# A change to a kernel

A Trainium2 kernel in Tile for eight cores. Each change is traced through the code before it is run; then its result is given, and at the end why.

## The inputs

From the reference program:

~~~python
D_MODEL = 1024
BATCH = 1
SEQ = 512
DEPTH = 2
GRID_W = 64
CTX_LEN = 256
MIX_WIDTH = D_MODEL
RET_WIDTH = MIX_WIDTH // 2
RET_HEADS = 8
RET_HEAD_DIM = RET_WIDTH // RET_HEADS
FOURIER_WIDTH = MIX_WIDTH // 4
FOURIER_GROUPS = 4
CONV_WIDTH = MIX_WIDTH // 4
CONV_GROUPS = 4
CHUNK = 128
ROPE_BASE = 10000.0
FFN_HIDDEN = ((8 * D_MODEL // 3 + 127) // 128) * 128
EPS = 1e-6
Q0 = 0
K0 = Q0 + RET_WIDTH
V0 = K0 + RET_WIDTH
G0 = V0 + RET_WIDTH
F0 = G0 + RET_WIDTH
CB0 = F0 + FOURIER_WIDTH
CC0 = CB0 + CONV_WIDTH
CH0 = CC0 + CONV_WIDTH
IN_WIDTH = CH0 + CONV_WIDTH
kernel_name = 'hybrid_retention_fourier_shortconv_dit'
_drawn_inputs = setup_float32
def setup_float32(seed: int = 0) -> dict:
    key = jax.random.key(0)
    ks = jax.random.split(key, 14)
    f32 = jnp.float32
    def nrm(k, shape, scale):
        return jax.random.normal(k, shape, f32) * scale
    base = np.log(2.0 ** (5.0 + np.arange(RET_HEADS)) - 1.0).astype(np.float32)
    return {
        'x': nrm(ks[0], (BATCH, SEQ, D_MODEL), 1.0),
        'c': nrm(ks[1], (BATCH, D_MODEL), 1.0),
        'ctx': nrm(ks[2], (BATCH, CTX_LEN, D_MODEL), 1.0),
        'c_ctx': nrm(ks[3], (D_MODEL,), 1.0),
        'w_mod': nrm(ks[4], (DEPTH, D_MODEL, 6 * D_MODEL), D_MODEL ** -0.5),
        'b_mod': nrm(ks[5], (DEPTH, 6 * D_MODEL), 0.02),
        'w_in': nrm(ks[6], (DEPTH, D_MODEL, IN_WIDTH), D_MODEL ** -0.5),
        'ret_decay_logit': jnp.asarray(base) + nrm(ks[7], (DEPTH, 2, RET_HEADS), 0.1),
        'mix_conv_w': nrm(ks[8], (DEPTH, 3, CONV_WIDTH), 3 ** -0.5),
        'w_out': nrm(ks[9], (DEPTH, MIX_WIDTH, D_MODEL), MIX_WIDTH ** -0.5),
        'ffn_w_up': nrm(ks[10], (DEPTH, D_MODEL, 2 * FFN_HIDDEN), D_MODEL ** -0.5),
        'ffn_conv_w': nrm(ks[11], (DEPTH, 3, 2 * FFN_HIDDEN), 3 ** -0.5),
        'ffn_w_down': nrm(ks[12], (DEPTH, FFN_HIDDEN, D_MODEL), FFN_HIDDEN ** -0.5),
        'final_norm_g': 1.0 + nrm(ks[13], (D_MODEL,), 0.05),
    }
def setup_float32(seed=0):
    import zlib
    import numpy as np
    out = dict(_drawn_inputs(seed))
    spreads = {}
    factors = {}
    for name, (base, spread) in spreads.items():
        noise = np.random.default_rng([zlib.crc32(name.encode()), seed]).standard_normal(out[name].shape)
        drawn = base * np.exp(spread * noise) if base else spread * noise
        out[name] = __import__('jax').numpy.asarray(drawn.astype(out[name].dtype))
    for name, factor in factors.items():
        out[name] = (out[name] * factor).astype(out[name].dtype)
    return out
def setup_inputs():
    return {k: jnp.asarray(v).astype(jnp.bfloat16) for k, v in setup_float32(0).items()}
~~~

## The kernel

This version passes the check below. Parts that the changes do not touch are left out, as marked.

~~~python
import numpy as np
import ml_dtypes
import concourse.bass as bass
from concourse import mybir
F32 = mybir.dt.float32
BF = mybir.dt.bfloat16
ALU = mybir.AluOpType
ACTF = mybir.ActivationFunctionType
AXES = ("core_a", "core_b", "hbm")
GROUPS = [list(range(8))]
EPS = 1e-6
HP = 352
PS = (128, 128, 96)
def input_shard_spec():
    return {
        "c": (None, AXES),
        "c_ctx": (AXES,),
        "w_mod": (None, AXES, None),
        "ret_decay_logit": (None, None, AXES),
        "mix_conv_w": (None, None, AXES),
        "ffn_w_down": (None, AXES, None),
    }
def _bf(a):
    return np.ascontiguousarray(a.astype(ml_dtypes.bfloat16))
def _tables():
# ... lines 26 to 29 left out
    dft = np.stack([np.cos(ae), -np.sin(ae), np.cos(ao), -np.sin(ao)], axis=1)
    dft = dft.reshape(2, 128, 4, 256).transpose(1, 0, 2, 3)
# ... lines 32 to 40 left out
    cos = np.tile(np.cos(ang), (4, 1))
# ... lines 42 to 49 left out
def kernel(tc, ins, outs):
# ... lines 51 to 60 left out
    with contextlib.ExitStack() as es:
        es.enter_context(tc.manual_schedule(engines={ET.PE, ET.DVE, ET.Activation, ET.SP}))
        W = es.enter_context(tc.sbuf_pool(name="w", bufs=1))
        X = es.enter_context(tc.sbuf_pool(name="xch", bufs=1))
        T = es.enter_context(tc.sbuf_pool(name="tmp", bufs=2))
        PM = es.enter_context(tc.psum_pool(name="pm", bufs=4))
        PA = es.enter_context(tc.psum_pool(name="pa", bufs=2))
        PT = es.enter_context(tc.psum_pool(name="pt", bufs=1))
        PJ = es.enter_context(tc.psum_pool(name="pj", bufs=1))
        dma = nc.sync.dma_start
        V = nc.vector
        misc = W.tile([128, 256], BF, name="misc")
        cc_raw = W.tile([128, 2], BF, name="cc_raw")
        xnat = W.tile([128, 1024], BF, name="xnat")
        wmc = {}
        def load_wm(l, c):
            t = X.tile([128, 2048], BF, name=f"wm{l}{c}", tag="wm", bufs=3)
            if l:
                V.memset(t[0:1, 0:1], 0.0)
            dma(out=t[:], in_=ins["w_mod"][l, :, c * 2048:(c + 1) * 2048])
            wmc[l, c] = t
        brow = W.tile([96, 128], BF, name="brow")
        dl = W.tile([128, 4], BF, name="dl")
        cwrow = W.tile([6, 2, HP], BF, name="cwrow")
        grow = W.tile([8, 128], BF, name="grow")
        mcw = W.tile([128, 6], BF, name="mcw")
        rope = W.tile([128, 2, 512], BF, name="rope")
        dft = W.tile([128, 2, 4, 256], BF, name="dft")
        chd = W.tile([64, 64], BF, name="chd")
        wi = [W.tile([128, 8, 224], BF, name=f"wi{l}") for l in range(2)]
        wv = [W.tile([128, 8, 192], BF, name=f"wv{l}") for l in range(2)]
        wf = [W.tile([128, 8, 64], BF, name=f"wf{l}") for l in range(2)]
        wo = [W.tile([128, 1024], BF, name=f"wo{l}") for l in range(2)]
        wu = [W.tile([128, 8, 2, HP], BF, name=f"wu{l}") for l in range(2)]
        wd = [W.tile([128, 3, 1024], BF, name=f"wd{l}") for l in range(2)]
# ... lines 96 to 108 left out
        def load_wo(l):
            dma(out=wo[l][0:64, :], in_=ins["w_out"][l, bass.ds(pid * 64, 64), :])
            dma(out=wo[l][96:128, :], in_=ins["w_out"][l, bass.ds(pid * 32 + 512, 32), :])
            dma(out=wo[l][64:96, :], in_=ins["w_out"][l, bass.ds(pid * 32 + 768, 32), :])
        def load_up(l, k):
            src = ins["ffn_w_up"][l].rearrange("(k p) n -> p k n", p=128)
            dma(out=wu[l][:, k:k + 4, 0, :], in_=src[:, k:k + 4, bass.ds(pid * HP, HP)])
            dma(out=wu[l][:, k:k + 4, 1, :], in_=src[:, k:k + 4, bass.ds(pid * HP + 2816, HP)])
        def load_down(l):
            for k in range(3):
                dma(out=wd[l][:PS[k], k, :], in_=ins["ffn_w_down"][l, 128 * k:128 * k + PS[k], :])
# ... lines 120 to 131 left out
        perm = misc[:, 128:256]
        def ag(dst, src, pat, stream):
            with tc.collective(replica_groups=GROUPS, shared_outs=[dst], sems=1, stream=stream) as cc:
                (r,) = cc.sems
                inc = cc.remote_dma_broadcast_einops(dst, src, remote_sem=r, repeat=pat)
                cc.wait_inc(r, inc, acquire=[dst])
        def ag2(dst, src, stream):
            with tc.collective(replica_groups=GROUPS, shared_outs=[dst[:]], sems=1, stream=stream) as cc:
                (r,) = cc.sems
                inc = cc.remote_dma_broadcast_einops(dst[:], src, remote_sem=r, repeat="R (p f) c -> S (R p) f c",
                                                     sizes={"f": 2})
                cc.wait_inc(r, inc, acquire=[dst[:]])
        def a2a(dst, src, stream):
            with tc.collective(replica_groups=GROUPS, shared_outs=[dst], sems=1, stream=stream) as cc:
                (r,) = cc.sems
                inc = cc.remote_dma_broadcast_einops(dst, src, remote_sem=r, rearrange="R p S f -> S p R f")
                cc.wait_inc(r, inc, acquire=[dst])
        BN = "CAB"
        I32 = mybir.dt.int32
        C0, C1, C2 = 0.63541677, -0.04858394, 0.00166861
        SV = float(np.sqrt(C2 * 2.0 ** -64))
        QA = C1 * 2.0 ** -64 / SV
        QB = C0 * 2.0 ** -64
        pend = []
        def tick():
            if pend:
                pend.pop(0)()
        def drain():
            while pend:
                tick()
        def neg_rsqrt(src, n, rows=128):
            xe = T.tile([rows, n], F32, name="rq_x", tag=f"rq_x{n}")
            t = T.tile([rows, n], F32, name="rq_t", tag=f"rq_t{n}")
            w = T.tile([rows, n], F32, name="rq_w", tag=f"rq_w{n}")
            r = T.tile([rows, n], F32, name="rq_r", tag=f"rq_r{n}", bufs=3)
            V.tensor_scalar(out=xe[:], in0=src, scalar1=EPS, scalar2=None, op0=ALU.add)
            tick()
            V.tensor_scalar(out=t[:].bitcast(I32), in0=xe[:].bitcast(I32), scalar1=1, scalar2=-1,
                            op0=ALU.logical_shift_right, op1=ALU.bitwise_xor)
            tick()
            V.scalar_tensor_tensor(out=w[:], in0=t[:], scalar=2.0 ** -64, in1=t[:], op0=ALU.mult, op1=ALU.mult)
            tick()
            V.scalar_tensor_tensor(out=w[:], in0=w[:], scalar=SV * 2.0 ** -64, in1=xe[:], op0=ALU.mult, op1=ALU.mult)
            tick()
            V.scalar_tensor_tensor(out=w[:], in0=w[:], scalar=QA, in1=w[:], op0=ALU.add, op1=ALU.mult)
            tick()
            V.scalar_tensor_tensor(out=r[:], in0=w[:], scalar=QB, in1=t[:], op0=ALU.add, op1=ALU.mult)
            tick()
            return r
        epsb = W.tile([128, 1], F32, name="epsb")
        V.memset(epsb[:], EPS)
        def root_a(src, n, rows=128):
            r = T.tile([rows, n], F32, name="rt", tag=f"rt{n}", bufs=3)
            nc.scalar.activation(r[:], src, ACTF.Sqrt, bias=epsb[:rows])
            return r
        def root(src, n, rows=128):
            r = root_a(src, n, rows)
            V.reciprocal(r[:], r[:])
            return r
        def preload(f):
            nc.scalar.activation(dmy[:], lnb[:] if f == ACTF.Silu else epsb[:], f)
        ones = W.tile([128, 128], BF, name="ones")
        V.memset(ones[:], 1.0 / 1024)
        nid = W.tile([128, 128], F32, name="nid")
        lnb = W.tile([128, 1], F32, name="lnb")
        V.memset(lnb[:], float(np.log(0.125)))
        warm_ = W.tile([128, 512], BF, name="warm")
        V.memset(warm_[:], 0.0)
        dmy = W.tile([128, 1], F32, name="dmy")
        nc.scalar.activation(dmy[:], lnb[:], ACTF.Silu)
        cs = W.tile([128, 2], BF, name="cs")
        nc.scalar.activation(cs[:], cc_raw[:], ACTF.Silu)
        pj = PJ.tile([128, 512], F32, name="pj")
        def warm(n):
            for _ in range(n):
                nc.tensor.matmul(pj[:], lhsT=warm_[:, 0:128], rhs=warm_[:], start=True, stop=True)
        nb = W.tile([128, 96], F32, name="nb")
        mod = [W.tile([128, 48, 2], F32, name=f"mod{l}") for l in range(2)]
        mrc = {}
        def mods_send(l, t0, t1, stream):
            mods_go(l, t0, t1, stream, mods_mm(l, t0, t1))
        def mods_mm(l, t0, t1):
            n = t1 - t0
            if l:
                pm_ = PM.tile([128, n, 2], F32, name="pmod", tag="mm")
            else:
                pm_ = PT.tile([128, n, 2], F32, name="pmod", tag="pt")
            for j in range(n):
                nc.tensor.matmul(pm_[:, j, :], lhsT=wmc[l, (t0 + j) // 16][:, ((t0 + j) % 16) * 128:((t0 + j) % 16 + 1) * 128],
                                 rhs=cs[:], start=True, stop=True)
            return pm_
        def mods_go(l, t0, t1, stream, pm_):
            n = t1 - t0
            snd = X.tile([128, n * 2], F32, name=f"ms{l}_{t0}")
            rcv = X.tile([128, 8, n * 2], F32, name=f"mr{n}", tag="mr")
            V.tensor_copy(snd[:], pm_[:].rearrange("p a b -> p (a b)"))
            ag(rcv[:], snd[:], "R p f -> S p R f", stream)
            mrc[l, t0] = rcv
        def mods_recv(l, t0, t1):
            n = t1 - t0
            m = mod[l][:, t0:t1, :]
            V.tensor_reduce(out=m.rearrange("p a b -> p (a b)"), in_=mrc[l, t0][:].rearrange("p r f -> p f r"),
                            axis=mybir.AxisListType.X, op=ALU.add)
            V.tensor_tensor(out=m, in0=nb[:, l * 48 + t0:l * 48 + t1].unsqueeze(2).to_broadcast([128, n, 2]), in1=m,
                            op=ALU.subtract)
        NU = 896
        dif = X.tile([128, NU], F32, name="dif")
        nc.gpsimd.iota(dif[:], pattern=[[1, NU]], base=-384, channel_multiplier=-1,
                       allow_small_or_imprecise_dtypes=True)
        Gm = [W.tile([128, NU], BF, name=f"G{l}") for l in range(2)]
        Gc = [W.tile([128, 640], BF, name=f"Gc{l}") for l in range(2)]
        def mask_a(l):
            a = X.tile([128, NU], F32, name="ma", bufs=2)
            nc.scalar.activation(a[:], dif[:], ACTF.Copy, scale=ld[:, 2 * l:2 * l + 1])
            return a
        def mask_e(l):
            lf, nlb = ld[:, 2 * l:2 * l + 1], nl[:, 2 * l + 1:2 * l + 2]
            e1 = X.tile([128, 640], BF, name="e1")
            e2 = X.tile([128, 640], BF, name="e2")
            nc.scalar.activation(e1[:], dif[:, 0:640], ACTF.Exp, bias=eb_[:, 2 * l:2 * l + 1], scale=lf)
            nc.scalar.activation(e2[:], dif[:, 0:640], ACTF.Exp, bias=eb_[:, 2 * l + 1:2 * l + 2], scale=nlb)
            nc.gpsimd.tensor_tensor(out=Gc[l][:], in0=e1[:], in1=e2[:], op=ALU.add)
        def mask_min(l, a):
            V.scalar_tensor_tensor(out=a[:], in0=dif[:], scalar=nl[:, 2 * l + 1:2 * l + 2], in1=a[:],
                                   op0=ALU.mult, op1=ALU.min)
        def mask_fin(l, a):
            nc.scalar.activation(Gm[l][:], a[:], ACTF.Exp, bias=lnb[:])
            V.scalar_tensor_tensor(out=Gm[l][:, 384:512], in0=ident, scalar=0.125, in1=Gm[l][:, 384:512],
                                   op0=ALU.mult, op1=ALU.add)
        z = W.tile([128, 4], F32, name="dz")
        za = W.tile([128, 4], F32, name="dza")
        ld = W.tile([128, 4], F32, name="ld")
        V.tensor_scalar(out=z[:], in0=dl[:], scalar1=0.0, scalar2=None, op0=ALU.min)
        V.scalar_tensor_tensor(out=za[:], in0=z[:], scalar=2.0, in1=dl[:], op0=ALU.mult, op1=ALU.subtract)
        nl = W.tile([128, 4], F32, name="nl")
        eb_ = W.tile([128, 4], F32, name="eb_")
        def decay_scalars():
            V.tensor_tensor(out=ld[:], in0=z[:], in1=za[:], op=ALU.subtract)
            V.tensor_scalar(out=nl[:], in0=ld[:], scalar1=-1.0, scalar2=None, op0=ALU.mult)
            for l in range(2):
                V.tensor_scalar(out=eb_[:, 2 * l:2 * l + 1], in0=ld[:, 2 * l:2 * l + 1], scalar1=512.0,
                                scalar2=lnb[:], op0=ALU.mult, op1=ALU.add)
                V.tensor_scalar(out=eb_[:, 2 * l + 1:2 * l + 2], in0=ld[:, 2 * l + 1:2 * l + 2], scalar1=256.0,
                                scalar2=lnb[:], op0=ALU.mult, op1=ALU.add)
        sqn = T.tile([96, 1024], BF, name="sqn", tag="xh", bufs=2)
        msn = T.tile([96, 1], F32, name="msn", bufs=1)
# ... lines 278 to 283 left out
        xh = T.tile([96, 1024], BF, name="xh", tag="xh", bufs=2)
        V.tensor_scalar(out=xh[:], in0=xnat[0:96, :], scalar1=rn[:], scalar2=None, op0=ALU.mult)
        mods_send(0, 0, 16, "M")
        decay_scalars()
        def bt(ap):
            return ap.unsqueeze(2).to_broadcast([128, 8, 32])
        def bk(ap):
            return ap.unsqueeze(1).to_broadcast([128, 8, 32])
        ptx = PM.tile([128, 8, 96], BF, name="ptx", tag="mm")
# ... lines 293 to 295 left out
        def send_x(b):
            hs = X.tile([128, 8, 32], BF, name=f"hs{b}")
            if b == 1:
                nc.scalar.copy(hs[:], ptx[:, :, 32 * b:32 * b + 32])
            else:
                V.tensor_copy(hs[:], ptx[:, :, 32 * b:32 * b + 32])
            hb = X.tile([128, 8, 8, 32], BF, name=f"h{b}")
            ag(hb[:], hs[:], "R p a b -> S p R a b", BN[b])
            xg[b] = hb
# ... lines 305 to 310 left out
        xall = W.tile([128, 3, 8, 32], F32, name="xall")
        xr = [xall[:, b] for b in range(3)]
        xrp = {}
        def load_xr_pe():
            p = PM.tile([128, 8, 96], BF, name="ptr", tag="mm")
            for k in range(8):
                nc.tensor.transpose(p[:, k, :], xnat[0:96, k * 128:(k + 1) * 128], ident[0:96, 0:96])
            xrp[0] = p
        def load_xr_out():
            V.tensor_copy(xall[:].rearrange("p b k t -> p k b t"), xrp[0][:].rearrange("p k (b t) -> p k b t", b=3))
        pb = PT.tile([128, 96], BF, name="pb", tag="pt")
        nc.tensor.transpose(pb[:], brow[:], ident[0:96, 0:96])
        V.tensor_scalar(out=nid[:], in0=ident, scalar1=-1.0, scalar2=None, op0=ALU.mult)
        V.tensor_scalar(out=nb[:], in0=pb[:], scalar1=-1.0, scalar2=None, op0=ALU.mult)
# ... lines 325 to 331 left out
        def prep_wi_t(l):
            p1 = (PA if l else PM).tile([64, 8, 128], BF, name="pwf", tag="pa" if l else "mm")
            for k in range(8):
                nc.tensor.transpose(p1[:, k, :], wf[l][:, k, :], ident)
            return p1
        def prep_wi_a(l):
            prep_wi_c(l, prep_wi_t(l))
        def prep_wi_c(l, p1):
            wfT = T.tile([64, 8, 128], BF, name="wfT", tag="xh", bufs=2)
            V.tensor_copy(wfT[:], p1[:])
            wfT_[l] = wfT
        def prep_wi_b(l):
            p2 = PM.tile([128, 8, 64], F32, name="mm", tag="mm")
            for k in range(8):
                nc.tensor.matmul(p2[:, k, :], lhsT=wfT_[l][:, k, :], rhs=chd[:], start=True, stop=True)
            nc.scalar.copy(wv[l][:, :, 64:128], p2[:])
        hbuf = {}
        psh = W.tile([128, 8, 2], F32, name="psh")
        def modulate(b, na=0, np_=0):
            s = 0 if b > 0 else 1
            hm = X.tile([128, 8, 256], BF, name=f"hm{b}", tag=f"rc{b}")
# ... lines 353 to 362 left out
        def gate(ap, after=None):
            if after is None:
                V.memset(ap, 0.0)
            else:
                V.tensor_copy(ap, after)
        def loads0():
            gate(rope[0:1, 0, 0:1])
            dma(out=rope[:], in_=rope_d[:, :, :])
            load_wm(0, 1)
            load_wm(0, 2)
            cwsrc = ins["ffn_conv_w"].rearrange("l t c -> (l t) c")
            dma(out=cwrow[:, 0, :], in_=cwsrc[:, bass.ds(pid * HP, HP)])
            dma(out=cwrow[:, 1, :], in_=cwsrc[:, bass.ds(pid * HP + 2816, HP)])
            dma(out=dft[:], in_=dft_d[:, :, :, :])
            load_wo(0)
        def loads0_ffn():
            gate(wu[0][0:1, 0, 0, 0:1])
            load_up(0, 0)
            load_up(0, 4)
            for h in range(3):
                load_wm(1, h)
            load_wi(1, 1)
        mcwf = W.tile([128, 6], F32, name="mcwf")
        dg = W.tile([128, 6, 32], BF, name="dg")
        def prep_dg():
            nc.gpsimd.tensor_copy(mcwf[0:32, :], mcw[0:32, :])
            for j in range(6):
                nc.gpsimd.tensor_scalar(out=dg[0:32, j, :], in0=ident[0:32, 0:32], scalar1=mcwf[0:32, j:j + 1],
                                        scalar2=None, op0=ALU.mult)
        rbuf, upre = {}, {}
        racc = {}
        def red_pre(b):
            ps = PA.tile([128, 8, 32], F32, name="psum_r", tag="pa")
            nc.tensor.matmul(ps[:].rearrange("p a b -> p (a b)"), lhsT=nid[:], rhs=xr[b].rearrange("p a b -> p (a b)"),
                             start=True, stop=False)
            racc[b] = ps
        def red_sum(b):
            pre = b in racc
            ps = racc.pop(b) if pre else PA.tile([128, 8, 32], F32, name="psum_r", tag="pa")
            for r in range(8):
                nc.tensor.matmul(ps[:].rearrange("p a b -> p (a b)"), lhsT=ident, rhs=rbuf[b][:, r, :],
                                 start=(r == 0 and not pre), stop=(r == 7))
            return ps, pre
        def red(b, mod_sc):
            red_fin(b, mod_sc, red_sum(b))
        def red_fin(b, mod_sc, acc):
            s = 0 if b > 0 else 1
            ps, pre = acc
            sq = T.tile([128, 8, 32], BF, name="sq", bufs=3)
            u = T.tile([128, 8, 32], F32, name="upre", bufs=3)
# ... lines 413 to 421 left out
        def sc_of(l, which):
            o = 24 * which + 8
            return lambda s: mod[l][:, o:o + 8, s]
        def nrm(b, l, which, fill=None):
            s = 0 if b > 0 else 1
            sq, u, acc = upre[b]
            ps = PT.tile([128, 32], F32, name="pn", tag="pt")
            for k in range(8):
                nc.tensor.matmul(ps[:], lhsT=ones[:], rhs=sq[:, k, :], start=(k == 0), stop=(k == 7))
            direct = (b > 0) == (which == 1)
            rs = root(ps[:], 32) if direct else neg_rsqrt(ps[:], 32)
            if fill:
                fill()
            if acc is not None:
                nc.scalar.mul(xr[b], acc[:], -1.0)
            hs = X.tile([128, 32, 8] if which == 0 else [128, 8, 32], BF, name=f"hs{b}")
            h1 = T.tile([128, 8, 32], F32, name="h1")
            V.tensor_tensor(out=h1[:], in0=u[:], in1=bk(rs[:]), op=ALU.mult)
            nsh = bt(mod[l][:, 24 * which:24 * which + 8, s])
            hv = hs[:].rearrange("p t k -> p k t") if which == 0 else hs[:]
            if direct and acc is None:
                V.scalar_tensor_tensor(out=hv, in0=h1[:], scalar=-1.0, in1=nsh, op0=ALU.mult, op1=ALU.subtract)
            else:
                V.tensor_tensor(out=hv, in0=h1[:], in1=nsh, op=ALU.subtract)
            if which == 0:
                hb = X.tile([128, 8, 32, 8], BF, name=f"h{b}")
                hbuf[b] = hb[:].rearrange("p r t k -> p k (r t)")
            else:
                hb = X.tile([128, 8, 8, 32], BF, name=f"h{b}")
                hbuf[b] = hb[:].rearrange("p r k t -> p k r t")
            ag(hb[:], hs[:], "R p a b -> S p R a b", BN[b])
        def proj_evac(b, l, goff, snd, ps, d, on_dve):
            s = 0 if b > 0 else 1
            if on_dve:
                V.tensor_tensor(out=snd[:, :, d:d + 2, :].rearrange("p s d t -> p d s t"),
                                in0=ps[:].rearrange("p d (s t) -> p d s t", s=8),
                                in1=mod[l][:, goff + d:goff + d + 2, s].unsqueeze(2).unsqueeze(3)
                                .to_broadcast([128, 2, 8, 32]), op=ALU.mult)
            else:
                for i in range(2):
                    nc.scalar.activation(snd[:, :, d + i, :], ps[:, i, :].rearrange("p (s t) -> p s t", s=8),
                                         ACTF.Copy, scale=mod[l][:, goff + d + i, s:s + 1])
        def proj_end(b, snd):
            rc = X.tile([128, 8, 256], BF, name=f"rc{b}")
            a2a(rc[:], snd[:].rearrange("p s d t -> p s (d t)"), BN[b])
            rbuf[b] = rc
        def proj_send(b, l, goff, lhs_fn, rhs_fn, nk):
            snd = X.tile([128, 8, 8, 32], BF, name=f"sd{b}")
            pss = []
            for g, ks in enumerate([range(nk - 1), [nk - 1]]):
                for d in range(0, 8, 2):
                    if g == 0:
                        pss.append(PM.tile([128, 2, 256], F32, name="mm", tag="mm"))
# ... lines 475 to 482 left out
        NB = (256, 512)
        qT = [W.tile([64, n], BF, name=f"qT{i}") for i, n in enumerate(NB)]
        kT = W.tile([64, 768], BF, name="kT")
        vf = W.tile([128, 6, 192], BF, name="vf")
        sg = W.tile([128, 6, 64], BF, name="sg")
        ccb = W.tile([96, 768], BF, name="ccb")
        zp = [W.tile([32, n + 2], BF, name=f"zp{i}") for i, n in enumerate(NB)]
# ... lines 490 to 492 left out
        y = [W.tile([128, n], BF, name=f"y{i}") for i, n in enumerate(NB)]
        def hk(b, k):
            return hbuf[b][:, k]
        qk_ = {}
        def inproj_q(b, l, kv_only=False):
            ps = PM.tile([128, 256], F32, name="mm", tag="mm")
            for k in range(8):
                nc.tensor.matmul(ps[:], lhsT=wi[l][:, k, 0:128], rhs=hk(b, k), start=(k == 0), stop=(k == 7))
            if b == 0:
                if not kv_only:
                    nc.scalar.copy(qT[0][:, :], ps[0:64, :])
                nc.scalar.copy(kT[:, 0:256], ps[64:128, :])
                return None
            qk = T.tile([128, 256], BF, name="qk")
            nc.scalar.copy(qk[:], ps[:])
            return qk
        def inproj_a(b, l, kv_only=False, mid=None, post=None):
            c0 = 256 * b
            qk = qk_.pop(b, None) or inproj_q(b, l, kv_only)
            x0 = 256 * (b - 1)
            if mid:
                mid()
            if not kv_only:
                pc = PM.tile([96, 256], F32, name="mm", tag="mm")
                for k in range(8):
                    nc.tensor.matmul(pc[:], lhsT=wi[l][:, k, 128:224], rhs=hk(b, k), start=(k == 0), stop=(k == 7))
            if post:
                post()
            if b > 0:
                pr = PA.tile([128, 256], F32, name="prope", tag="pa")
                nc.tensor.matmul(pr[:], lhsT=perm, rhs=qk[:], start=True, stop=True)
                ra = T.tile([128, 256], BF, name="ra")
                rb = T.tile([128, 256], BF, name="rb")
                V.tensor_tensor(out=ra[:], in0=qk[:], in1=rope[:, 0, x0:x0 + 256], op=ALU.mult)
                V.tensor_tensor(out=rb[:], in0=pr[:], in1=rope[:, 1, x0:x0 + 256], op=ALU.mult)
                V.tensor_tensor(out=qT[1][:, x0:x0 + 256], in0=ra[0:64, :], in1=rb[0:64, :], op=ALU.add)
                V.tensor_tensor(out=kT[:, c0:c0 + 256], in0=ra[64:128, :], in1=rb[64:128, :], op=ALU.add)
            if not kv_only:
                nc.scalar.copy(ccb[0:32, c0:c0 + 256], pc[0:32, :])
                nc.scalar.copy(ccb[64:96, c0:c0 + 256], pc[64:96, :])
                i, z0 = (0, 0) if b == 0 else (1, 256 * (b - 1))
                V.tensor_tensor(out=zp[i][:, 1 + z0:1 + z0 + 256], in0=pc[32:64, :],
                                in1=ccb[0:32, c0:c0 + 256], op=ALU.mult)
        def inproj_b(b, l, kv_only=False, mid=None):
            nv = 64 if kv_only else 192
            pv = PM.tile([128, 2, 192], F32, name="mm", tag="mm")
            for j in range(2):
                if j and mid:
                    mid()
                for k in range(8):
                    nc.tensor.matmul(pv[:, j, 0:nv], lhsT=hbuf[b][:, k, 128 * j:128 * j + 128], rhs=wv[l][:, k, 0:nv],
                                     start=(k == 0), stop=(k == 7))
            V.tensor_copy(vf[:, 2 * b:2 * b + 2, 0:nv], pv[:, :, 0:nv])
        def inproj(b, l, kv_only=False):
            inproj_a(b, l, kv_only)
            inproj_b(b, l, kv_only)
        def gates(i):
            t0, nt = ((0, 2), (2, 4))[i]
            nc.scalar.activation(sg[:, t0:t0 + nt, :], vf[:, t0:t0 + nt, 128:192], ACTF.Silu)
        sts = {}
        def score(i, l, j, how="dve"):
            n = NB[i]
            ps = PM.tile([128, n], F32, name="mm", tag="mm")
            nc.tensor.matmul(ps[:], lhsT=kT[:, 128 * j:128 * j + 128], rhs=qT[i][:, :], start=True, stop=True)
            jt = j if i == 0 else j - 2
            if i == 1 and j < 2:
                g = Gc[l][:, 128 - 128 * j:128 - 128 * j + n]
            else:
                g = Gm[l][:, 384 - 128 * jt:384 - 128 * jt + n]
            st = T.tile([128, n], BF, name="st", tag=f"st{i}", bufs=6 if i else 2)
            if how == "dve":
                V.tensor_tensor(out=st[:], in0=ps[:], in1=g, op=ALU.mult)
            else:
                sr = T.tile([128, n], BF, name="sr", bufs=3)
                nc.scalar.copy(sr[:], ps[:])
                (nc.gpsimd if how == "pool" else V).tensor_tensor(out=st[:], in0=sr[:], in1=g, op=ALU.mult)
            sts[i, j] = st
        po_, pg_, rr_ = {}, {}, {}
        def ov(i, tiles, first, last, halves=(0, 2)):
            for t0 in halves[:NB[i] // 256]:
                if first:
                    po_[i, t0] = PA.tile([128, 2, 64], F32, name="po", tag="pa")
                po = po_[i, t0]
                for jj, j in enumerate(tiles):
                    for t in range(2):
                        nc.tensor.matmul(po[:, t, :], lhsT=sts[i, j][:, 128 * (t0 + t):128 * (t0 + t) + 128],
                                         rhs=vf[:, j, 0:64], start=(first and jj == 0 and t == 0),
                                         stop=(last and jj == len(tiles) - 1 and t == 1))
        def head_sq(i, t0):
            osq = T.tile([128, 2, 64], F32, name="osq")
            nc.scalar.activation(osq[:], po_[i, t0][:], ACTF.Square, scale=0.125)
            ms = T.tile([128, 2], F32, name="ms", bufs=3)
            V.tensor_reduce(out=ms[:], in_=osq[:], axis=mybir.AxisListType.X, op=ALU.add)
            return ms
        def head_mul(i, t0, rr):
            g0 = t0 if i == 0 else t0 + 2
            pg = T.tile([128, 2, 64], BF, name="pg")
            V.tensor_tensor(out=pg[:], in0=po_[i, t0][:], in1=sg[:, g0:g0 + 2, :], op=ALU.mult)
            V.reciprocal(rr[:], rr[:])
            yn = T.tile([128, 2, 64], BF, name="yn", bufs=3)
            for t in range(2):
                V.tensor_scalar(out=yn[:, t, :], in0=pg[:, t, :], scalar1=rr[:, t:t + 1], scalar2=None, op0=ALU.mult)
            rr_[i, t0] = yn
        def head_norm(i, t0=0):
            ms = head_sq(i, t0)
            head_mul(i, t0, root_a(ms[:], 2))
        def head_out(i, t0=0):
            py = PM.tile([64, 2, 128], BF, name="mm", tag="mm")
            for t in range(2):
                nc.tensor.transpose(py[:, t, :], rr_[i, t0][:, t, :], ident)
            nc.scalar.mul(y[i][0:64, 128 * t0:128 * t0 + 256], py[:].rearrange("p a b -> p (a b)"), 1.0)
        def mconv(i, l):
            n = NB[i]
            c0 = 0 if i == 0 else 256
            pc = PM.tile([128, n], F32, name="mm", tag="mm")
            for t in range(3):
                nc.tensor.matmul(pc[64:96, :], lhsT=dg[0:32, 3 * l + t, :], rhs=zp[i][:, t:t + n],
                                 start=(t == 0), stop=(t == 2), tile_position=(0, 64))
            return pc
        def mconv_out(i, pc):
            n = NB[i]
            c0 = 0 if i == 0 else 256
            V.tensor_tensor(out=y[i][64:96, :], in0=pc[64:96, :], in1=ccb[64:96, c0:c0 + n], op=ALU.mult)
        fs_ = {}
        def four_prep():
            fs = T.tile([128, 2, 2, 64], BF, name="fs", bufs=1)
            V.tensor_tensor(out=fs[:, 0], in0=vf[:, 2:4, 64:128], in1=vf[:, 4:6, 64:128], op=ALU.add)
            V.tensor_tensor(out=fs[:, 1], in0=vf[:, 2:4, 64:128], in1=vf[:, 4:6, 64:128], op=ALU.subtract)
            fs_[0] = fs
        def four(i):
            if i == 0:
                pf = PT.tile([128, 256], F32, name="pf", tag="pt")
                for k in range(4):
                    kt, cs_ = divmod(k, 2)
                    nc.tensor.matmul(pf[96:128, :], lhsT=vf[:, kt, 64 + 32 * cs_:96 + 32 * cs_], rhs=dft[:, kt, cs_, :],
                                     start=(k == 0), stop=(k == 3), tile_position=(0, 96))
                nc.scalar.mul(y[0][96:128, :], pf[96:128, :], 1.0 / 16)
            else:
                fs = fs_[0]
                pf = PT.tile([128, 2, 256], F32, name="pf", tag="pt")
                for eo in range(2):
                    for k in range(4):
                        kt, cs_ = divmod(k, 2)
                        nc.tensor.matmul(pf[96:128, eo, :], lhsT=fs[:, eo, kt, 32 * cs_:32 * cs_ + 32],
                                         rhs=dft[:, kt, 2 * eo + cs_, :], start=(k == 0), stop=(k == 3),
                                         tile_position=(0, 96))
                fs_[1] = pf
        def four_out():
            nc.scalar.mul(y[1][96:128, :].rearrange("p (s e) -> p e s", e=2), fs_[1][96:128, :, :], 512.0 ** -0.5)
        wsnd = {}
        def wout(b, l, ds=(0, 2, 4, 6), engs=(0, 1, 0, 1)):
            i, z0 = (0, 0) if b == 0 else (1, 256 * (b - 1))
            if ds[0] == 0:
                wsnd[b] = X.tile([128, 8, 8, 32], BF, name=f"sd{b}")
            for d, e in zip(ds, engs):
                ps = PM.tile([128, 2, 256], F32, name="mm", tag="mm")
                for j in range(2):
                    nc.tensor.matmul(ps[:, j, :], lhsT=wo[l][:, (d + j) * 128:(d + j) * 128 + 128],
                                     rhs=y[i][:, z0:z0 + 256], start=True, stop=True)
                proj_evac(b, l, 16, wsnd[b], ps, d, e)
            if ds[-1] == 6:
                proj_end(b, wsnd[b])
        def finish_mix(l, tiles, first):
            ov(1, tiles, first, True, (0,))
            head_norm(1)
            four_out()
            pc = mconv(1, l)
            ov(1, tiles, first, True, (2,))
            mconv_out(1, pc)
            ms = head_sq(1, 2)
            warm(1)
            head_out(1)
            rt = root_a(ms[:], 2)
            head_mul(1, 2, rt)
            warm(1)
            wout(1, l)
            red_pre(1)
            head_out(1, 2)
            if l == 0:
                score(0, 0, 0)
                score(0, 0, 1)
                four(0)
            else:
                warm(1)
            wout(2, l)
            if l == 0:
                mconv_out(0, mconv(0, 0))
        cw = W.tile([128, 3, 2, 6], F32, name="cw")
        dcv = W.tile([128, 2, 3, 3, 128], BF, name="dcv")
        def prep_dcv(l):
            for p in range(1 if l else 0, 3):
                for t in range(3):
                    V.tensor_scalar(out=dcv[:PS[p], l, p, t, 0:PS[p]], in0=ident[:PS[p], :PS[p]],
                                    scalar1=cw[:PS[p], p, 1, 3 * l + t:3 * l + t + 1], scalar2=None, op0=ALU.mult)
        def prep_cw():
            pc = PT.tile([128, 3, 2, 6], BF, name="pcw", tag="pt")
            for k in range(3):
                for v in range(2):
                    nc.tensor.transpose(pc[:PS[k], k, v, :], cwrow[:, v, 128 * k:128 * k + PS[k]], ident[0:6, 0:6])
            V.tensor_copy(cw[:, 0:2], pc[:, 0:2])
            V.tensor_copy(cw[:96, 2], pc[:96, 2])
        ub = [W.tile([128, 3, 2, n + 2], BF, name=f"ub{i}") for i, n in enumerate(NB)]
        for i, n in enumerate(NB):
            nc.gpsimd.memset(ub[i][:, :, :, 0:1], 0.0)
            nc.gpsimd.memset(ub[i][:, :, :, n + 1:n + 2], 0.0)
        aT = [W.tile([128, 3, n], BF, name=f"aT{i}") for i, n in enumerate(NB)]
        def up(b, l, p, mid=None):
            i, z0 = (0, 0) if b == 0 else (1, 256 * (b - 1))
            m = PS[p]
            ps = PM.tile([128, 2, 256], F32, name="mm", tag="mm")
            for v in range(2):
                if v and mid:
                    mid()
                for k in range(8):
                    nc.tensor.matmul(ps[:m, v, :], lhsT=wu[l][:, k, v, 128 * p:128 * p + m], rhs=hk(b, k),
                                     start=(k == 0), stop=(k == 7))
            nc.scalar.copy(ub[i][:m, p, :, 1 + z0:1 + z0 + 256], ps[:m])
        cvs = {}
        def fconv_mid(b, l, p, on_pe):
            i = 0 if b == 0 else 1
            t0, t1 = ((0, 256), (0, 255), (255, 512))[b]
            m = PS[p]
            cv = T.tile([128, 2, 258], BF, name="cv", bufs=3)
            for v in ((0,) if on_pe else (1, 0)):
                nc.scalar.activation(cv[:m, v, 0:t1 - t0], ub[i][:m, p, v, t0 + 1:t1 + 1], ACTF.Copy,
                                     scale=cw[:m, p, v, 3 * l + 1:3 * l + 2])
            cvs[b, p] = (cv, on_pe)
        def fconv(b, l, p):
# ... lines 721 to 725 left out
            sl = T.tile([128, 258], BF, name="sl")
            if on_pe:
                pg = PA.tile([128, 257], F32, name="pgc", tag="pa")
# ... lines 729 to 731 left out
            def tap(t, v):
                V.scalar_tensor_tensor(out=cv[:m, v, 0:n], in0=ub[i][:m, p, v, t0 + t:t1 + t],
                                       scalar=cw[:m, p, v, 3 * l + t:3 * l + t + 1], in1=cv[:m, v, 0:n],
                                       op0=ALU.mult, op1=ALU.add)
            def fin():
                nc.scalar.activation(sl[:m, 0:n], pg[:m, 0:n] if on_pe else cv[:m, 1, 0:n], ACTF.Silu)
                V.tensor_tensor(out=aT[i][:m, p, t0:t1], in0=cv[:m, 0, 0:n], in1=sl[:m, 0:n], op=ALU.mult)
            return [lambda t=t, v=v: tap(t, v) for v in ((0,) if on_pe else (1, 0)) for t in (0, 2)] + [fin]
        def fconv_all(b, l, p):
            for f in fconv(b, l, p):
                f()
        def down(b, l):
            i, z0 = (0, 0) if b == 0 else (1, 256 * (b - 1))
            proj_send(b, l, 40, lambda k, d: wd[l][:PS[k], k, d * 128:d * 128 + 128],
                      lambda k: aT[i][:PS[k], k, z0:z0 + 256], 3)
        mods_recv(0, 0, 16)
        V.tensor_scalar(out=psh[:], in0=mod[0][:, 0:8, :], scalar1=-1.0, scalar2=None, op0=ALU.mult)
        load_xr_pe()
        load_xr_out()
        warm(5)
        modulate(0, 2)
        loads0()
        modulate(1, 2)
        inproj_a(0, 0, post=lambda: prep_wi_a(0))
        modulate(2, 3)
        inproj_a(1, 0, mid=lambda: prep_wi_b(0))
        a1 = mask_a(1)
        mask_e(1)
# ... lines 760 to 769 left out
        inproj_b(2, 0)
        preload(ACTF.Silu)
        four_prep()
        score(1, 0, 2, "pool")
        score(1, 0, 3)
        score(1, 0, 4, "pool")
        score(1, 0, 5)
        score(1, 0, 0, "act")
        score(1, 0, 1)
        mods_recv(0, 16, 48)
        gates(1)
        gates(0)
        preload(ACTF.Sqrt)
        four(1)
        finish_mix(0, (2, 3, 5, 1, 0, 4), True)
        red(1, sc_of(0, 1))
        ov(0, (0, 1), True, True)
        ctx = {}
        def fill_mix():
            ctx["ms"] = head_sq(0, 0)
            ctx["rr"] = root_a(ctx["ms"][:], 2)
        nrm(1, 0, 1, fill_mix)
        gate(wv[1][0:1, 0, 0:1])
        load_wi(1, 2)
        gate(wd[0][0:1, 0, 0:1])
        load_down(0)
        head_mul(0, 0, ctx["rr"])
        warm(3)
        pmod1 = mods_mm(1, 0, 48)
        mods_go(1, 0, 48, "M", pmod1)
        prep_cw()
        head_out(0)
        acc2 = red_sum(2)
        wout(0, 0, engs=(1, 0, 1, 0))
        red_fin(2, sc_of(0, 1), acc2)
        def ffn_chain(units, l, pe_units, hooks=None):
            prev = None
            for n_, u in enumerate(units):
                up(u[0], l, u[1])
                fconv_mid(u[0], l, u[1], u in pe_units)
# ... lines 810 to 815 left out
            def last():
                fconv_all(prev[0], l, prev[1])
            return last
        def loads1_c():
            gate(wu[1][0:1, 0, 0, 0:1], ub[1][0:1, 0, 0, 1:2])
            load_up(1, 0)
            load_up(1, 4)
        def loads1_b():
            gate(wi[1][0:1, 0, 0:1])
            load_wi(1, 0)
            load_wo(1)
        def loads1_d():
            gate(wd[1][0:1, 0, 0:1])
            load_down(1)
            dma(out=grow[:], in_=ins["final_norm_g"].rearrange("(t c) -> t c", c=128))
        AB = [(b, p) for b in (1, 2) for p in range(3)]
        last = ffn_chain(AB + [(0, 0)], 0, ((1, 2), (2, 1), (2, 2)), {
            0: (lambda: mods_recv(1, 0, 48), lambda: prep_dcv(0), lambda: nrm(2, 0, 1), lambda: preload(ACTF.Silu),
                lambda: prep_wi_a(1)),
            1: (loads1_c, lambda: red(0, sc_of(0, 1)), lambda: prep_wi_b(1)),
            2: (lambda: nrm(0, 0, 1),), 3: (loads1_b,), 4: (loads1_d,)})
        down(1, 0)
        last()
        down(2, 0)
        red(1, sc_of(1, 0))
        up(0, 0, 1, lambda: nrm(1, 1, 0))
        fconv_mid(0, 0, 1, True)
        red(2, sc_of(1, 0))
        pend.extend(fconv(0, 0, 1))
        up(0, 0, 2, lambda: nrm(2, 1, 0))
        drain()
        fconv_mid(0, 0, 2, True)
        qk_[1] = inproj_q(1, 1)
        fconv_all(0, 0, 2)
        preload(ACTF.Sqrt)
        down(0, 0)
        prep_dcv(1)
        inproj_a(1, 1)
        inproj_b(1, 1)
        red(0, sc_of(1, 0))
        inproj_a(2, 1, mid=lambda: (nrm(0, 1, 0), preload(ACTF.Silu)))
        inproj_b(2, 1)
        four_prep()
        score(1, 1, 2, "pool")
        score(1, 1, 4)
        score(1, 1, 3, "pool")
        score(1, 1, 5)
        gates(1)
        preload(ACTF.Sqrt)
        inproj_a(0, 1, kv_only=True)
        inproj_b(0, 1, kv_only=True)
        score(1, 1, 0)
        score(1, 1, 1, "act")
        four(1)
        ov(1, (4, 5, 2, 3), True, False)
        finish_mix(1, (0, 1), False)
        red(1, sc_of(1, 1))
        warm(1)
        nrm(1, 1, 1)
        warm(2)
        red(2, sc_of(1, 1))
        warm(3)
        nrm(2, 1, 1)
        preload(ACTF.Silu)
        warm(3)
        gT = W.tile([128, 2, 8], F32, name="gT")
        pgt = PT.tile([128, 8], BF, name="pg", tag="pt")
        nc.tensor.transpose(pgt[:], grow[:], ident[0:8, 0:8])
        for i in range(2):
            V.tensor_scalar(out=gT[:, i], in0=pgt[:], scalar1=2.0 * i - 1, scalar2=None, op0=ALU.mult)
        ffn_chain(AB, 1, ((2, 1), (2, 2)))()
        preload(ACTF.Sqrt)
        down(1, 1)
        down(2, 1)
        def red_out(b, halves=None):
            sq = T.tile([128, 8, 32], BF, name="sq", bufs=3)
            u = T.tile([128, 8, 32], BF, name="uo")
            def bh(h):
                return gT[:, 0, 4 * h:4 * h + 4].unsqueeze(2).to_broadcast([128, 4, 32])
# ... lines 895 to 909 left out
        def stat_out(b, sq, u):
            ps = PT.tile([32, 1], F32, name="pn", tag="pt")
            for k in range(8):
                nc.tensor.matmul(ps[:], lhsT=sq[:, k, :], rhs=ones[:, 0:1], start=(k == 0), stop=(k == 7))
            pfs = []
            for h in range(2):
                pf = PM.tile([32, 4, 128], BF, name="pfo", tag="mm")
                for k in range(4):
                    nc.tensor.transpose(pf[:, k, :], u[:, 4 * h + k, :], ident)
                pfs.append(pf)
            rs = root(ps[:], 1, 32)
            return pfs, rs
        so, frs = {}, {}
        hp = None
        for b in (1, 2):
            so[b] = red_out(b, hp)
            if b == 1:
                hp = []
                for h in range(2):
                    ps = PM.tile([128, 4, 32], F32, name="psum_h", tag="mm")
# ... lines 930 to 934 left out
            fn = X.tile([32, 1024], BF, name=f"fn{b}", tag=f"sd{b}")
# ... lines 936 to 938 left out
            fr = X.tile([128, 2, 1024], BF, name=f"fr{b}", tag="wm", bufs=3)
# ... lines 940 to 946 left out
~~~

## The check

Each version is built for the chip and then run in the instruction-level simulator with its race detector on. The run must end, and the outputs must be finite and agree with the reference within bounds. A version can fail by a data race, a semaphore race, a deadlock, NaN or inf, wrong values, a read of memory that it has not written, or a refusal by the build. The simulator fills memory that was never written with NaN and refuses most reads of bytes that still belong to an earlier tile. Tile gives a tile its slot at its first write; tiles of one tag take their slots in the order in which the code first writes them, while other ready work may be reordered; a deadlock over slots is found when the kernel is built. The race detector takes semaphore waits and drains, with what follows from them, as order. Queue order serves between TensorE's matmuls and transposes, except in the row-tile case below; on another engine it does not order a compute instruction's write after an earlier compute instruction's read, whatever the distance. It also counts as data races, when nothing orders them, two engines on one PSUM bank and 32-partition quadrant, reads included; two matmuls from different row tiles of one tiling mode into one bank and quadrant; and two Pool instructions in which different Q7 cores both read or both write the same 16 partitions, the cores being counted from each operand's start partition. A wait on an engine's compute instruction covers its earlier compute instructions. Most reads of SBUF or PSUM bytes last written under another tensor's name are refused, padding included.

## Change 1, to the kernel above

~~~diff
--- before.py
+++ after.py
@@ -546,8 +546,7 @@
         def inproj(b, l, kv_only=False):
             inproj_a(b, l, kv_only)
             inproj_b(b, l, kv_only)
-        def gates(i):
-            t0, nt = ((0, 2), (2, 4))[i]
+        def gates(t0, nt):
             nc.scalar.activation(sg[:, t0:t0 + nt, :], vf[:, t0:t0 + nt, 128:192], ACTF.Silu)
         sts = {}
         def score(i, l, j, how="dve"):
@@ -567,6 +566,23 @@
                 nc.scalar.copy(sr[:], ps[:])
                 (nc.gpsimd if how == "pool" else V).tensor_tensor(out=st[:], in0=sr[:], in1=g, op=ALU.mult)
             sts[i, j] = st
+        def score2(l, js, h, how="dve"):
+            z0 = 256 * h
+            ps = PM.tile([128, 2, 256], F32, name="mm", tag="mm")
+            for jj, j in enumerate(js):
+                nc.tensor.matmul(ps[:, jj, :], lhsT=kT[:, 128 * j:128 * j + 128], rhs=qT[1][:, z0:z0 + 256],
+                                 start=True, stop=True)
+                if (1, j) not in sts or h == 0:
+                    sts[1, j] = T.tile([128, 512], BF, name="st", tag="st1", bufs=6)
+            src = ps
+            if how != "dve":
+                src = T.tile([128, 2, 256], BF, name="sr", bufs=3)
+                nc.scalar.copy(src[:], ps[:])
+            for jj, j in enumerate(js):
+                g0 = (128 - 128 * j if j < 2 else 384 - 128 * (j - 2)) + z0
+                g = (Gc if j < 2 else Gm)[l][:, g0:g0 + 256]
+                (nc.gpsimd if how == "pool" else V).tensor_tensor(out=sts[1, j][:, z0:z0 + 256], in0=src[:, jj, :],
+                                                                  in1=g, op=ALU.mult)
         po_, pg_, rr_ = {}, {}, {}
         def ov(i, tiles, first, last, halves=(0, 2)):
             for t0 in halves[:NB[i] // 256]:
@@ -596,11 +612,20 @@
         def head_norm(i, t0=0):
             ms = head_sq(i, t0)
             head_mul(i, t0, root_a(ms[:], 2))
-        def head_out(i, t0=0):
+        def head_mul_neg(i, t0, ms):
+            g0 = t0 if i == 0 else t0 + 2
+            pg = T.tile([128, 2, 64], BF, name="pg")
+            pend.append(lambda: V.tensor_tensor(out=pg[:], in0=po_[i, t0][:], in1=sg[:, g0:g0 + 2, :], op=ALU.mult))
+            rr = neg_rsqrt(ms[:], 2)
+            yn = T.tile([128, 2, 64], BF, name="yn", bufs=3)
+            for t in range(2):
+                V.tensor_scalar(out=yn[:, t, :], in0=pg[:, t, :], scalar1=rr[:, t:t + 1], scalar2=None, op0=ALU.mult)
+            rr_[i, t0] = yn
+        def head_out(i, t0=0, sign=1.0):
             py = PM.tile([64, 2, 128], BF, name="mm", tag="mm")
             for t in range(2):
                 nc.tensor.transpose(py[:, t, :], rr_[i, t0][:, t, :], ident)
-            nc.scalar.mul(y[i][0:64, 128 * t0:128 * t0 + 256], py[:].rearrange("p a b -> p (a b)"), 1.0)
+            nc.scalar.mul(y[i][0:64, 128 * t0:128 * t0 + 256], py[:].rearrange("p a b -> p (a b)"), sign)
         def mconv(i, l):
             n = NB[i]
             c0 = 0 if i == 0 else 256
@@ -614,29 +639,27 @@
             c0 = 0 if i == 0 else 256
             V.tensor_tensor(out=y[i][64:96, :], in0=pc[64:96, :], in1=ccb[64:96, c0:c0 + n], op=ALU.mult)
         fs_ = {}
-        def four_prep():
+        def four_prep(eng):
             fs = T.tile([128, 2, 2, 64], BF, name="fs", bufs=1)
-            V.tensor_tensor(out=fs[:, 0], in0=vf[:, 2:4, 64:128], in1=vf[:, 4:6, 64:128], op=ALU.add)
-            V.tensor_tensor(out=fs[:, 1], in0=vf[:, 2:4, 64:128], in1=vf[:, 4:6, 64:128], op=ALU.subtract)
+            eng.tensor_tensor(out=fs[:, 0], in0=vf[:, 2:4, 64:128], in1=vf[:, 4:6, 64:128], op=ALU.add)
+            eng.tensor_tensor(out=fs[:, 1], in0=vf[:, 2:4, 64:128], in1=vf[:, 4:6, 64:128], op=ALU.subtract)
             fs_[0] = fs
-        def four(i):
-            if i == 0:
-                pf = PT.tile([128, 256], F32, name="pf", tag="pt")
-                for k in range(4):
-                    kt, cs_ = divmod(k, 2)
-                    nc.tensor.matmul(pf[96:128, :], lhsT=vf[:, kt, 64 + 32 * cs_:96 + 32 * cs_], rhs=dft[:, kt, cs_, :],
-                                     start=(k == 0), stop=(k == 3), tile_position=(0, 96))
-                nc.scalar.mul(y[0][96:128, :], pf[96:128, :], 1.0 / 16)
-            else:
-                fs = fs_[0]
-                pf = PT.tile([128, 2, 256], F32, name="pf", tag="pt")
-                for eo in range(2):
-                    for k in range(4):
-                        kt, cs_ = divmod(k, 2)
-                        nc.tensor.matmul(pf[96:128, eo, :], lhsT=fs[:, eo, kt, 32 * cs_:32 * cs_ + 32],
-                                         rhs=dft[:, kt, 2 * eo + cs_, :], start=(k == 0), stop=(k == 3),
-                                         tile_position=(0, 96))
-                fs_[1] = pf
+        def four0():
+            pf = PT.tile([128, 256], F32, name="pf", tag="pt")
+            for k in range(4):
+                kt, cs_ = divmod(k, 2)
+                nc.tensor.matmul(pf[96:128, :], lhsT=vf[:, kt, 64 + 32 * cs_:96 + 32 * cs_], rhs=dft[:, kt, cs_, :],
+                                 start=(k == 0), stop=(k == 3), tile_position=(0, 96))
+            nc.scalar.mul(y[0][96:128, :], pf[96:128, :], 1.0 / 16)
+        def four(eo):
+            fs = fs_[0]
+            if eo == 0:
+                fs_[1] = PT.tile([128, 2, 256], F32, name="pf", tag="pt")
+            for k in range(4):
+                kt, cs_ = divmod(k, 2)
+                nc.tensor.matmul(fs_[1][96:128, eo, :], lhsT=fs[:, eo, kt, 32 * cs_:32 * cs_ + 32],
+                                 rhs=dft[:, kt, 2 * eo + cs_, :], start=(k == 0), stop=(k == 3),
+                                 tile_position=(0, 96))
         def four_out():
             nc.scalar.mul(y[1][96:128, :].rearrange("p (s e) -> p e s", e=2), fs_[1][96:128, :, :], 512.0 ** -0.5)
         wsnd = {}
@@ -652,16 +675,20 @@
                 proj_evac(b, l, 16, wsnd[b], ps, d, e)
             if ds[-1] == 6:
                 proj_end(b, wsnd[b])
-        def finish_mix(l, tiles, first):
+        def finish_mix(l, tiles, first, post=None):
             ov(1, tiles, first, True, (0,))
-            head_norm(1)
+            ms = head_sq(1, 0)
+            preload(ACTF.Sqrt)
+            head_mul_neg(1, 0, ms)
+            four(1)
+            pc = mconv(1, l)
+            if post:
+                post()
+            ov(1, tiles, first, True, (2,))
             four_out()
-            pc = mconv(1, l)
-            ov(1, tiles, first, True, (2,))
             mconv_out(1, pc)
             ms = head_sq(1, 2)
-            warm(1)
-            head_out(1)
+            head_out(1, 0, -1.0)
             rt = root_a(ms[:], 2)
             head_mul(1, 2, rt)
             warm(1)
@@ -671,7 +698,7 @@
             if l == 0:
                 score(0, 0, 0)
                 score(0, 0, 1)
-                four(0)
+                four0()
             else:
                 warm(1)
             wout(2, l)
@@ -769,19 +796,19 @@
         inproj_a(2, 0)
         inproj_b(2, 0)
         preload(ACTF.Silu)
-        four_prep()
-        score(1, 0, 2, "pool")
-        score(1, 0, 3)
-        score(1, 0, 4, "pool")
-        score(1, 0, 5)
-        score(1, 0, 0, "act")
-        score(1, 0, 1)
+        gates(2, 2)
+        gates(0, 2)
+        gates(4, 2)
+        four_prep(nc.gpsimd)
+        score2(0, (2, 3), 0)
+        score2(0, (4, 5), 0, "act")
+        score2(0, (0, 1), 0)
+        score2(0, (2, 3), 1, "pool")
+        score2(0, (4, 5), 1, "pool")
+        score2(0, (0, 1), 1)
+        four(0)
+        finish_mix(0, (2, 3, 0, 1, 4, 5), True)
         mods_recv(0, 16, 48)
-        gates(1)
-        gates(0)
-        preload(ACTF.Sqrt)
-        four(1)
-        finish_mix(0, (2, 3, 5, 1, 0, 4), True)
         red(1, sc_of(0, 1))
         ov(0, (0, 1), True, True)
         ctx = {}
@@ -855,20 +882,21 @@
         red(0, sc_of(1, 0))
         inproj_a(2, 1, mid=lambda: (nrm(0, 1, 0), preload(ACTF.Silu)))
         inproj_b(2, 1)
-        four_prep()
-        score(1, 1, 2, "pool")
-        score(1, 1, 4)
-        score(1, 1, 3, "pool")
-        score(1, 1, 5)
-        gates(1)
-        preload(ACTF.Sqrt)
+        four_prep(nc.gpsimd)
+        gates(2, 4)
+        score2(1, (2, 3), 0)
+        score2(1, (4, 5), 0, "act")
+        score2(1, (2, 3), 1, "pool")
+        score2(1, (4, 5), 1, "pool")
         inproj_a(0, 1, kv_only=True)
         inproj_b(0, 1, kv_only=True)
-        score(1, 1, 0)
-        score(1, 1, 1, "act")
-        four(1)
-        ov(1, (4, 5, 2, 3), True, False)
-        finish_mix(1, (0, 1), False)
+        score2(1, (0, 1), 0)
+        ov(1, (2, 3, 4, 5), True, False, (0,))
+        four(0)
+        def late():
+            score2(1, (0, 1), 1, "act")
+            ov(1, (2, 3, 4, 5), True, False, (2,))
+        finish_mix(1, (0, 1), False, late)
         red(1, sc_of(1, 1))
         warm(1)
         nrm(1, 1, 1)
~~~

### Trace

1. The hunks, in order.
- `gates(t0, nt)`: direct tile ranges on `sg` and `vf`.
- `score2`: two key tiles per PSUM tile of tag `mm`, one half of the queries, writing halves of the `st1` tiles (bufs 6), with `sr` (bufs 3) on the other paths.
- `head_mul_neg`: uses `neg_rsqrt(ms[:], 2)` and `pend`; `head_out` gains `sign`.
- `four_prep(eng)`; `four` split into `four0()` and `four(eo)`, PSUM tag `pt`.
- `finish_mix`: gains `post`, moves `four(1)`, `mconv` and `four_out`.
- Layer 0 calls: gates, `four_prep(nc.gpsimd)`, six `score2`, `four(0)`, `finish_mix`, and only then `mods_recv(0, 16, 48)`.
- Layer 1 calls: the same style, with `late` as `post`.

2. `gates`. Are all six tiles covered? Layer 0 covers 2-3, 0-1 and 4-5. Layer 1 covers 2-5 with `gates(2, 4)`, as `(2, 4)` did before. Layer 1 reads only `sg[:, 2:6]` through `g0 = t0 + 2`. Covered.

3. `score2` indices. For j=0, h=0: g0 = 128, Gc columns 128:384. For j=1, h=1: g0 = 0+256, columns 256:512 of 640. For j=2, h=0: Gm 384:640; j=5, h=1: 384-384+256 = 256:512. The old slices were `128 - 128 * j` and `384 - 128 * jt` with width 512, and each half matches its part. The PSUM tile is 2 x 256 x 4 = 2048 bytes, one bank. Both matmuls use start=True on disjoint columns, and nothing accumulates after, so clearing the bits costs nothing. The evacuation comes through a dependency on the matmuls. Pool gets `sr` in SBUF, never PSUM, because `how == "pool"` takes the `src` copy.

4. `st1` slots. Layer 0, h=0 creates j = 2,3,4,5,0,1: six tiles, six slots. At h=1 the key exists and h is 1, so no tile is created and columns 256:512 of the same tile are written. Layer 1, h=0 creates 2,3,4,5 and later 0,1, whose slots come from layer 0 tiles last read by layer 0's `ov`, long before. Each `ov` for t0=0 reads columns 0:256, written at h=0; t0=2 reads 256:512, written at h=1. In layer 1 `late` writes the h=1 halves of 0 and 1 before `ov(1, tiles, first, True, (2,))`. No cycle here.

5. `ov` accumulation. In layer 1, po[1,0] opens with tiles 2,3,4,5 and closes in `finish_mix` with 0,1 and first False. po[1,2] opens in `late` and closes right after. The two tiles are in two PA slots, two banks, so the start flag of one leaves the other alone. PA has two slots; `red_pre(1)` needs a third tile after po[1,0] was last read by `head_mul_neg`. That is satisfied.

6. `head_mul_neg`. `pend` is empty on entry: in layer 0 nothing has been appended before, and in layer 1 `drain()` and the earlier ticks emptied it. The appended lambda runs at the first `tick()`, after the add in `neg_rsqrt`, so `pg` is written before the two `tensor_scalar` reads. The root is negative, `yn` is negative, and `head_out(1, 0, -1.0)` restores the sign. The second half keeps `root_a` plus reciprocal and sign 1.0. Signs agree.

7. `four`. `four(0)` allocates `pf` of 2 x 256 fp32, one bank; `four(1)` writes the other half with start=True. Does that start destroy the first group? It clears bits, not data, and the eo=0 group was already finished, so its values stay. The `pt` slot is released after `four_out`; between `four(0)` and `four_out` no other `pt` tile is written (`neg_rsqrt`, `mconv` and `late` use none). `four0` follows afterwards.

8. `four_prep` on Pool. Operands are `vf` and `fs`, both SBUF; 128 partitions from 0, so every core stays on its own partitions. Legal by the engine's access rule.

9. PM slots. The `mconv` tile is live through `post`, where `score2` takes one more tile, then until `mconv_out`. Two of four slots; `head_out` takes a third. No deadlock. New `rq_*2` tiles are a few bytes per partition.

10. The moved `mods_recv`. Who writes `mod[0][:, 16:24, :]`? `mods_recv` writes `m = mod[l][:, t0:t1, :]`. The early call `mods_recv(0, 0, 16)` writes columns 0:16 only. Columns 16:48 come from `mods_recv(0, 16, 48)`, which was before `finish_mix(0, ...)` and now stands after it.

11. Does `finish_mix` read them? It calls `wout(1, l)` and `wout(2, l)`. `wout` calls `proj_evac(b, l, 16, wsnd[b], ps, d, e)`, goff = 16. First trip: d=0, e=0, ACT, `scale=mod[l][:, goff + d + i, s:s + 1]` with i=0,1: columns 16 and 17. Second trip: d=2, e=1, DVE reads columns 18:20 by `mod[l][:, goff + d:goff + d + 2, s]`. Last trip: d=6, DVE, columns 22:24. All of these are the layer 0 attention gate.

12. Could the scheduler put the write first? Tile derives a dependency from traced order: the read is traced first, so the later DVE write is a write after read and is held behind it. DVE and ACT are under `manual_schedule` too, so their code order stands. `mod` is a W tile of one buffer under its own name; its slot exists since the first write at 0:16, so the build has no reason to stop. The bytes of columns 16:24 hold only the never-written fill.

13. Could an omitted line write them? Lines 760-769 are left out, and the `mods_send(0, 16, 48)` that fills `mrc[0, 16]` must lie in an unseen line. A second receive there would make the printed call redundant; nothing printed shows one, and the printed receive is the only visible writer. Layer 1 has no such fault: `mods_recv(1, 0, 48)` is run in the hooks of layer 0's `ffn_chain`.

14. Consequence: the first ACT evacuation of `wout(1, 0)` takes its per-partition scale from never-written SBUF. The root event is an uninitialised read. No race, deadlock or refusal was found ahead of it. The forecast is a failure by a read of memory never written, with NaN as the nearest alternative label.

Verdict before the run: it reads memory that it has not written, or goes out of bounds (chance of passing: 4 in 100).

### Result

The version read memory that it had not written, or went out of bounds.

~~~text
concourse.bass_interp.WorkerFailure: Worker process crashed during simulation: 1 (exit code 1), 3 (exit code 1), 5 (exit code 1), 6 (exit code 1)
Worker 1 raised RuntimeError: Attempt to read data for sbuf tensor mod0_173 (id: 38) accessed memory that's uninitialized
(The other workers' errors are in this exception's `raised`, and on stderr.)
~~~

## Trying a fix

Steps 10, 11 and 14 found it: `mod0_173`, id 38, is `mod[0]`, whose columns 16:24 `wout` reads before `mods_recv(0, 16, 48)` fills them. Worker 1 raised this; 3, 5 and 6 also crashed, errors unprinted. The receive must precede `finish_mix`; layer 1's already does.

~~~diff
--- before.py
+++ after.py
@@ -808,6 +808,6 @@
         score2(0, (0, 1), 1)
         four(0)
+        mods_recv(0, 16, 48)
         finish_mix(0, (2, 3, 0, 1, 4, 5), True)
-        mods_recv(0, 16, 48)
         red(1, sc_of(0, 1))
         ov(0, (0, 1), True, True)
~~~

The reduction and the subtraction now write columns 16:48 before `wout` traces its reads, so ACT and DVE wait for valid gates. The receive adds no tile and no PSUM use, and its exchange was already received before `finish_mix` in the passing kernel. The remaining risk is a second fault in `score2`, the negated root or the Pool `four_prep`, which the early stop may have hidden; their indices, signs and slots agree on recount. Chance of passing: 89 in 100.

The patched version passed the check.

The run confirms the cause and that no second fault hides behind it, in the simulator; the patched version was not run on a chip. The patch cures the fault. "The receive must precede `finish_mix`" is too strong: it need only precede `wout(1, l)`, so `post=lambda: mods_recv(0, 16, 48)` is another place. The patch that was run gives up the late receive: the DVE work inside `finish_mix` stands behind the receive in code order, as in the passing kernel.

## Why change 1 failed

Dependencies follow the written order: a consumer written before its producer does not wait for it. The rule is Tile's, which tracks accesses as they are traced. In the passing kernel the receive stood before `gates(1)`, ahead of `finish_mix`, and that placement alone protected the gate reads.

The code's order is the same on a chip: the gate would multiply by whatever SBUF held, so nothing would make its results right.

The trace in hindsight. The forecast was right. Steps 10 to 12 decided it: the moved call, the column ranges and goff = 16 recount correctly, and the first trip does read columns 16 and 17.

Step 7's claim that no other `pt` tile comes between holds: `neg_rsqrt` takes SBUF, `mconv` takes `mm`, and `late` takes `mm` and `pa`.

Step 13 touched left-out lines and rested on the printed writer being the only one. The message names the tile but not the columns; together with the pass of the patched version, which moves that one call, it settles the doubt: no unseen line filled those columns in time. Step 14's forecast that the read itself is reported, not a later NaN, is confirmed too.

To carry over. When a change moves the call that fills part of a persistent tile, list the column ranges that every helper between the old and new place reads, through nested calls and offsets such as goff, and check that each is written earlier in the code.
